# A change to a kernel

A Trainium2 kernel in raw Bass. Each change is traced through the code before it is run; then its result is given, and at the end why.

## The inputs

From the reference program:

~~~python
D_MODEL = 1024
BATCH = 1
SEQ = 256
DEPTH = 2
GRID_W = 64
NA_HEADS = 4
NA_HEAD_DIM = 64
NA_KH = 8
NA_KW = 16
NA_QB = 16
MLA_HEADS = 4
MLA_Q_LORA = 256
MLA_KV_LORA = 128
MLA_NOPE = 64
MLA_ROPE = 32
MLA_V = 64
GQA_HEADS = 8
GQA_KV_HEADS = 2
GQA_HEAD_DIM = 64
N_BRANCHES = 3
FFN_HIDDEN = -(-8 * D_MODEL // (3 * 256)) * 256
Q_BLOCK = 128
ROPE_THETA = 10000.0
AXIAL_THETA = 10000.0
NORM_EPS = 1e-6
N_MOD = 6
DEPTH_2 = 1
LRU_WIDTH = 512
LRU_BLOCKS = 8
LRU_BLOCK_DIM = LRU_WIDTH // LRU_BLOCKS
LRU_C = 8.0
CONV_WIDTH = 4
GDN_HEADS = 4
GDN_DK = 128
GDN_DV = 128
GDN_CHUNK = 64
SB_HEADS = 8
SB_DH = 64
SB_BLOCK = 128
GLA_HEADS = 4
GLA_DK = 128
GLA_DV = 128
GLA_GATE_RANK = 16
GLA_TAU = 16.0
GLA_CHUNK = 16
N_BRANCHES_2 = 4
BRANCH_WIDTH = 512
N_EXPERTS = 16
N_GROUPS = 4
EXPERTS_PER_GROUP = N_EXPERTS // N_GROUPS
TOP_K = 2
D_EXPERT = 512
LN_EPS = 1e-5
DN_ALPHA = (2 * DEPTH_2) ** 0.25
DN_BETA = (8 * DEPTH_2) ** -0.25
D_IN = sum(IN_SPLITS)
_drawn_inputs = setup_inputs
def setup_inputs(seed=0):
    out = dict(first_inputs(seed))
    for name, value in second_inputs(seed + 1).items():
        if name != "x":
            out[name + "_2"] = value
    return out
def setup_inputs(seed=0):
    import zlib
    import numpy as np
    out = dict(_drawn_inputs(seed))
    spreads = {}
    factors = {'mla_q_norm_g': 3.308, 'gqa_q_norm_g': 8.0, 'gqa_k_norm_g': 3.313, 'gdn_norm_w_2': 2.757}
    for name, (base, spread) in spreads.items():
        noise = np.random.default_rng([zlib.crc32(name.encode()), seed]).standard_normal(out[name].shape)
        drawn = base * np.exp(spread * noise) if base else spread * noise
        out[name] = __import__('jax').numpy.asarray(drawn.astype(out[name].dtype))
    for name, factor in factors.items():
        out[name] = (out[name] * factor).astype(out[name].dtype)
    return out
~~~

## The kernel

This version passes the check below. Parts that the changes do not touch are left out, as marked.

~~~python
import numpy as np
import concourse.bass as bass
from concourse import mybir
from contextlib import ExitStack
P = 128
D = 1024
S = 256
TILES = S // P
KD = D // P
DEPTH = 2
EPS = 1e-6
LN_EPS = 1e-5
# ... lines 13 to 64 left out
def new_sem(nc, name):
    return nc.alloc_semaphore(name + LAYER[0])
class Count:
    def __init__(self, nc, name):
        self.sem = new_sem(nc, name)
        self.n = 0
def done(eng, ins, s):
    ins.then_inc(s.sem, 1)
    s.n += 1
    eng.wait_ge(s.sem, s.n)
# ... lines 75 to 77 left out
class Ring:
    def __init__(self, nc, name, raw, pair, units, scaled=(), scale=None, acc=None, pieces=None):
# ... lines 80 to 82 left out
        self.landed = [new_sem(nc, f"{name}_landed{s}") for s in range(self.depth)]
        self.hi_done = new_sem(nc, f"{name}_hi_done")
        self.lo_done = new_sem(nc, f"{name}_lo_done")
        self.used = new_sem(nc, f"{name}_units_used")
        self.value, count = [], [0] * self.depth
        for n, parts in enumerate(units):
            count[n % self.depth] += 16 * len(parts)
            self.value.append(count[n % self.depth])
# ... lines 91 to 94 left out
        if scaled:
            self.acc_step = Count(nc, f"{name}_acc_step")
            self.reduced = new_sem(nc, f"{name}_acc_reduced")
            self.acc_left = new_sem(nc, f"{name}_acc_left")
# ... lines 99 to 105 left out
    def feed(self, sp, through):
        for n in range(self.issued, min(through + self.depth + 1, len(self.units))):
            if n >= self.depth:
                sp.wait_ge(self.lo_done, n - self.depth + 1)
            for at, k, width, c0, c1, src in self.units[n]:
                dst = self.raw[:, n % self.depth, at:at + k * width].rearrange("p (k n) -> p k n", k=k)[:, :, c0:c1]
                sp.dma_start(dst, src).then_inc(self.landed[n % self.depth], 16)
# ... lines 113 to 155 left out
    def view(self, n, part, k, width, at=0):
        return self.pair[:, self.order[n] % self.pairs, part, at:at + k * width].rearrange("p (k n) -> p k n", k=k)
# ... lines 158 to 163 left out
def program(nc, A, OUT):
    es = ExitStack()
    with es:
        def sb(name, shape, stack=es, dtype=FP):
            return stack.enter_context(nc.sbuf_tensor(name + LAYER[0], shape, dtype))
# ... lines 169 to 187 left out
        half_set = new_sem(nc, "half_set")
        strips_written = new_sem(nc, "na_strips_written")
        strips = nc.dram_tensor("na_bias_strips", [DEPTH, 64, 4, 7 * 64], FP, kind="Internal").ap()
# ... lines 191 to 193 left out
        class Turn:
            def __init__(self, tag, src, pair, scale=None, bias=None, flat=None, bank0=4):
                self.tag, self.src, self.pair, self.scale, self.bias, self.flat, self.bank0 = \
                    tag, src, pair, scale, bias, flat, bank0
                self.turned, self.hi_out, self.lo_out, self.flat_out = (
                    new_sem(nc, f"{tag}_{n}") for n in ("turned", "hi_out", "lo_out", "flat_out"))
# ... lines 200 to 241 left out
        class Norm:
# ... lines 243 to 275 left out
            def vector(self, dve):
                if self.add is not None:
                    for q in range(4):
                        t, cut = q // 2, slice((q % 2) * 512, (q % 2) * 512 + 512)
                        done(dve, nc.vector.tensor_tensor(self.tmp[:, q % 2, :], ps[4 + q][:, :], self.add[:, cut], ALU.mult),
                             self.added)
                        done(dve, nc.vector.tensor_tensor(x[:, t, cut], x[:, t, cut], self.tmp[:, q % 2, :], ALU.add),
# ... lines 283 to 301 left out
        class Ada:
# ... lines 303 to 321 left out
            def leave(self, dve, bank):
# ... lines 323 to 326 left out
                dst, add = self.plan[g](i)
                src = ps[bank][:, :] if self.ring.pieces[g] == 2 else ps[bank][:, 0:8]
                nc.vector.tensor_tensor(dst, src, add, ALU.add).then_inc(self.ring.acc_left, 1)
# ... lines 330 to 338 left out
        def products(ring, job, out, pe=None, ready=None):
# ... lines 340 to 353 left out
        def project(tag, ring, jobs, banks=8, extra=None, pace=4, norm=None, ada=None, ada_banks=(6, 7)):
            extra = extra or {}
# ... lines 356 to 358 left out
            for g, job in enumerate(jobs):
# ... lines 360 to 365 left out
                job.left = ((act_out if job.act else dve_out).sem, n_out[job.act])
            def shape(job, g):
                return ps[g % banks][:, 0:job.width if job.kind == "tok" else S]
# ... lines 369 to 383 left out
            with nc.Block() as block:
                @block.sync
                def _(sp):
                    if "sync_first" in extra:
                        extra["sync_first"](sp)
                    ring.feed(sp, ring.ahead(jobs[-1].unit, look))
                    if "sync" in extra:
                        extra["sync"](sp)
                @block.tensor
                def _(pe):
                    if norm is not None:
                        norm.tensor(pe)
                    for g, job in enumerate(jobs):
# ... lines 397 to 400 left out
                        if g >= banks:
                            pe.wait_ge(*jobs[g - banks].left)
                        fresh = norm is not None and job.k0 + job.k > max((j.k0 + j.k for j in jobs[:g]), default=0)
                        ins = products(ring, job, shape(job, g), pe, norm.ready if fresh else None)
# ... lines 405 to 407 left out
                    if "tensor" in extra:
                        extra["tensor"](pe)
                @block.scalar
                def _(act):
                    if norm is not None:
                        norm.scalar(act)
                    drain(act, True, act_out)
                    if "scalar" in extra:
                        extra["scalar"](act)
                @block.vector
                def _(dve):
                    if norm is not None:
                        norm.vector(dve)
                    drain(dve, False, dve_out, extra["vector"](dve) if "vector" in extra else None)
                    while ada is not None and ada.done_dve < ada.done_pe:
                        ada.leave(dve, ada_banks[ada.done_dve % 2])
                if norm is not None or "gpsimd" in extra:
                    @block.gpsimd
                    def _(pool):
                        if norm is not None:
                            norm.gpsimd(pool)
                        if "gpsimd" in extra:
                            extra["gpsimd"](pool)
        class Beside:
            def __init__(self, tag, ring, jobs, banks):
                self.ring, self.jobs, self.banks = ring, jobs, banks
                self.out_sem = {act: new_sem(nc, f"{tag}_{'act' if act else 'dve'}_out") for act in (True, False)}
                self.summed = new_sem(nc, f"{tag}_summed")
                self.issued, self.gone = 0, {True: 0, False: 0}
                n_summed, n_out = 0, {True: 0, False: 0}
                for job in jobs:
# ... lines 439 to 442 left out
                    job.left = (self.out_sem[job.act], n_out[job.act])
            def bank(self, g):
                job = self.jobs[g]
                return ps[self.banks[g % len(self.banks)]][:, 0:job.width if job.kind == "tok" else S]
            def multiply(self, pe, n):
                for g in range(self.issued, min(self.issued + n, len(self.jobs))):
# ... lines 449 to 451 left out
                    if g >= len(self.banks):
                        pe.wait_ge(*self.jobs[g - len(self.banks)].left)
# ... lines 454 to 462 left out
        def copy_out(act, dst):
            return lambda src: nc.scalar.activation(dst, src, ACT.Copy) if act else nc.vector.tensor_copy(dst, src)
        def split_fm(tag, src, pair, chunks):
            hi_done = new_sem(nc, f"{tag}_hi")
# ... lines 467 to 480 left out
        def gated_hidden(tag, ring, units, blocks, gain, norm=None, ada=None, sync_first=None):
# ... lines 482 to 484 left out
            with ExitStack() as st:
# ... lines 486 to 488 left out
                gated, multiplied, acted, turned, hi_out, lo_out, chain = (Count(nc, f"{tag}_{n}") for n in
                    ("gated", "multiplied", "acted", "turned", "hi_out", "lo_out", "dve_step"))
                reduced_in = [0] * (blocks + 1)
                with nc.Block() as block:
# ... lines 493 to 498 left out
                    def _(pe):
                        def hidden(n, up):
# ... lines 501 to 503 left out
                            for t in range(TILES):
                                first = n == 0 and up == 0 and t == 0 and norm is not None
                                ins = products(ring, Job(gu(n, up), "tok", t, 256, True, None),
                                               ps[up][:, t * 256:(t + 1) * 256], pe, norm.ready if first else None)
# ... lines 508 to 529 left out
                        if norm is not None:
                            norm.tensor(pe)
# ... lines 532 to 545 left out
                    def _(act):
                        if norm is not None:
                            norm.scalar(act)
                        for n in range(blocks):
# ... lines 550 to 553 left out
                            nc.scalar.activation(flat(sig[:, :, :]), ps[0][:, :], ACT.Sigmoid).then_inc(gated.sem, 1)
# ... lines 555 to 563 left out
                    def _(dve):
                        if norm is not None:
                            norm.vector(dve)
                        for n in range(blocks):
                            ring.lo(dve, ring.ahead(gu(n, 0), 2))
                            dve.wait_ge(gated.sem, n + 1)
# ... lines 570 to 596 left out
                    if norm is not None:
                        @block.gpsimd
                        def _(pool):
                            norm.gpsimd(pool)
# ... lines 601 to 606 left out
        def hidden_units(blocks, gate, up, down):
            units = []
            for n in range(blocks):
                units += [[(0, 8, 256, 0, 256, gate(n))], [(0, 8, 256, 0, 256, up(n))]]
                if n:
                    units.append([(0, 2, D, 0, D, down(n - 1))])
            units.append([(0, 2, D, 0, D, down(blocks - 1))])
# ... lines 614 to 630 left out
        def layers():
# ... lines 632 to 635 left out
            def add(unit):
                units.append(unit)
# ... lines 638 to 644 left out
            def ada_next(pending):
                unit = next(pending, None)
                if unit is not None:
                    scaled.append(add(unit))
            groups = []
            def pending_ada(js):
                for l, j in js:
                    groups.append((l, j))
                    yield from ada_units(l, j)
            def layer_units(l, beside_proj, beside_gates, beside_ffn):
                w = {"proj": [], "gates": [], "branch": [], "out": []}
                p = pending_ada(beside_proj)
                for c0 in range(0, 1952, 256):
                    w["proj"].append(add_cols("w_in", l, c0, min(c0 + 256, 1952)))
                    ada_next(p)
                p = pending_ada(beside_gates)
                for b in range(12):
                    w["gates"].append(add_cols("w_in", l, 1952 + 256 * b, 2208 + 256 * b))
                    if b >= 7:
                        ada_next(p)
                for nb in range(2):
                    n0, n1 = 512 * nb, 512 * nb + 512
                    def part(name, row, k):
                        return (row * 512, k, 512, 0, 512, cols(name, l, n0, n1))
                    w["branch"].append((add([part("w_br_na", 0, 2), part("w_br_mla", 2, 2)]),
                                        add([part("w_br_gqa", 0, 4)])))
                for nb in range(4):
                    w["out"].append(add_cols("w_out", l, 256 * nb, 256 * nb + 256))
# ... lines 673 to 675 left out
                def down(n):
                    w["dn"].append(add([(0, 2, D, 0, D, A["ffn_w_down"][l, 256 * n:256 * n + 256, :]
# ... lines 678 to 680 left out
                for n in range(n_hidden):
                    pair = []
                    for up in range(2):
                        c0 = FFN * up + 256 * n
                        pair.append(add_cols("ffn_w_gate_up", l, c0, c0 + 256))
                        if many or (up and n in (1, 3, 5, 7)):
                            ada_next(p)
                    w["gu"].append(pair)
# ... lines 689 to 697 left out
            with ExitStack() as st:
# ... lines 699 to 721 left out
                rows_loaded = new_sem(nc, "gate_rows_loaded")
# ... lines 723 to 727 left out
                def make_strips(sp, l):
                    for h in range(4):
                        src = bass.AP(A["na_rpb"].tensor, (l * 4 + h) * 465 + 4 * 31 + 15, [[31, 7], [-1, 64], [1, 64]])
                        dst = strips[l, :, h, :].rearrange("q (r c) -> r q c", r=7)
                        sp.dma_start(dst, src).then_inc(strips_written, 16)
                setup(ring, silu_c, cols_l, load_gate_row, rows_loaded)
                for l in range(DEPTH):
                    LAYER[0] = f"_{l}"
                    w = where[l]
                    first_sem = new_sem(nc, "layer_sems_from")
# ... lines 738 to 742 left out
                    with ExitStack() as s2:
# ... lines 744 to 747 left out
                        norm = Norm("ffn", s2, ring, w["gu"][0][0], Gf[l], mods[l][:, 24:32])
# ... lines 749 to 753 left out
                        gated_hidden("ffnh", ring, (lambda n, up, w=w: w["gu"][n][up], lambda n, w=w: w["dn"][n]), n_hidden,
                                     lambda n, t: None, norm=norm, ada=ada, sync_first=rows_ahead)
                    last_sem = new_sem(nc, "layer_sems_to")
# ... lines 757 to 759 left out
        def setup(ring, silu_c, cols_l, load_gate_row, rows_loaded):
            with ExitStack() as st:
                raw = [sb(f"raw_rows_{l}", [P, P], st) for l in range(DEPTH)]
                sg = sb("sigmoid_c", [P, 8], st)
                tables_in, x_in, small, turned, copied, squashed, silud = (new_sem(nc, f"setup_{n}") for n in
# ... lines 765 to 814 left out
        def attention(l, ring, w, col, mod, gain, gate_rows, ada, rows_loaded, make_strips, sg3, o_tok):
            v, a = nc.vector, nc.scalar
            with ExitStack() as s3:
# ... lines 818 to 822 left out
                bias_loaded, gains_loaded, lora_loaded = (new_sem(nc, n) for n in
# ... lines 824 to 827 left out
                for b in range(4):
                    act = b % 2 == 0
                    jobs.append(Job(w["proj"][b // 2], "fm", b % 2, S, act, copy_out(act, na_qk[:, b, :])))
                for u in range(6):
                    width = 160 if u == 5 else 256
                    for t in range(TILES):
                        act = t == 0
                        jobs.append(Job(w["proj"][2 + u], "tok", t, width, act,
# ... lines 836 to 851 left out
                with ExitStack() as s4:
                    norm = Norm("mix", s4, ring, w["proj"][0], gain, mod[:, 0:8],
                                add=gate_rows[:, 1, :] if l else None, middle=None if l else FirstAda(ring, ada),
                                scale_ready=None if l else (ada.step.sem, 1))
                    project("proj", ring, jobs, banks=6, norm=norm, ada=ada,
                            extra={"sync_first": feed_first, "sync": load_small})
# ... lines 858 to 875 left out
                for h in range(4):
                    base = 64 * (h % 2)
                    heads.append((na_qk[base:base + 64, h // 2, :], na_qk[base:base + 64, 2 + h // 2, :],
                                  (lambda h: lambda kt: p1[:, kt, VA + 64 * h:VA + 64 * h + 64])(h), 64 ** -0.5,
                                  na_bias[:, :, h, :, :].rearrange("p t r c -> p t (r c)")))
                for h in range(4):
                    heads.append((mT[:, 0, h, :], mT[:, 1, h, :], (lambda h: lambda kt: mla_v[:, kt, h, :])(h),
                                  96 ** -0.5, None))
                for h in range(8):
                    base, kv = 64 * (h % 2), h // 4
                    block_k = 4 if kv == h % 2 else 5
                    heads.append((gqaT[base:base + 64, h // 2, :], gqaT[base:base + 64, block_k, :],
                                  (lambda kv: lambda kt: p1[:, kt, VC + 64 * kv:VC + 64 * kv + 64])(kv), 64 ** -0.5, None))
                N = len(heads)
                gates = Beside("gates", ring, [Job(w["gates"][b], "tok", t, 256, True,
                               (lambda dst: lambda src: a.activation(dst, src, ACT.Tanh, scale=0.5))(
# ... lines 892 to 894 left out
                (biased, scored, maxed, expd, turned, copied, mixed, out, c_turned, c_out, lifted, m_turned, m_out,
                 g_turned, g_out, squares_summed) = (new_sem(nc, f"att_{n}") for n in
# ... lines 897 to 1058 left out
                                    dve.wait_ge(biased, 1)
                                done(dve, v.scalar_tensor_tensor(bias, src, scale, bias, ALU.mult, ALU.add), chain)
                                src = bias
                            done(dve, v.tensor_reduce(stat[:, i % 2, 1, :], src, AX, ALU.max), chain)
                            if i >= 2:
                                dve.wait_ge(out, i - 1)
                            v.tensor_scalar(stat[:, i % 2, 0, :], stat[:, i % 2, 1, :], -1.0 if bias is not None else -scale,
                                            None, ALU.mult).then_inc(maxed, 1)
                        def leave(n):
                            dve.wait_ge(expd, 2 * n + 2)
                            done(dve, v.reciprocal(stat[:, n % 2, 3, :], stat[:, n % 2, 2, :]), chain)
                            dve.wait_ge(mixed, n + 1)
                            v.tensor_tensor(o_tok[:, :, 64 * n:64 * n + 64],
                                            ps[2 + n % 2][:, 0:P].rearrange("p (t d) -> p t d", t=TILES),
                                            stat[:, n % 2, 3, :].unsqueeze(2).broadcast_to([P, TILES, 64]),
                                            ALU.mult).then_inc(out, 1)
                        prep = prepare()
                        next(prep)
                        for i in range(N + 1):
                            if i < N:
                                top(i)
                            for g in gates_in(i):
                                if g % 2 == 0:
                                    ring.lo(dve, ring.ahead(gates.jobs[g].unit, 2))
                                if g in (3, 4, 6, 7, 9, 11):
                                    next(prep)
                            if i >= 1:
                                leave(i - 1)
                        while ada.done_dve < ada.done_pe:
                            ada.leave(dve, 5)
                    @block.scalar
                    def _(act):
                        def prepare():
                            for c in range(3):
                                act.wait_ge(c_turned, 3 if c == 2 else 2)
                                src = ps[4 + c // 2][:, (c % 2) * S:(c % 2 + 1) * S]
                                for t in range(TILES):
                                    ins = a.activation(cT[c][t], src[:, t * P:(t + 1) * P], ACT.Copy, scale=col[:, 64 + c:65 + c])
                                ins.then_inc(c_out, 1)
                            yield
                            for i in range(2):
                                for half in range(2):
                                    act.wait_ge(m_turned, 2 * i + half + 1)
                                    a.activation(mT[:, i, 2 * half:2 * half + 2, :].rearrange("p b s -> p (b s)"),
                                                 ps[4 + half][0:96, :], ACT.Copy).then_inc(m_out, 1)
                                yield
                            for b in range(3):
                                act.wait_ge(g_turned, b + 1)
                                a.activation(gqaT[:, 2 * b:2 * b + 2, :].rearrange("p b s -> p (b s)"), ps[4 + b % 2][:, :],
                                             ACT.Copy).then_inc(g_out, 1)
                                yield
                        def exps(i):
                            scale, bias = heads[i][3:5]
                            act.wait_ge(maxed, i + 1)
                            if i >= 2:
                                act.wait_ge(turned, i - 1)
                            for t in range(TILES):
                                src = ps[i % 2][:, t * S:(t + 1) * S] if bias is None else bias[:, t, :]
                                a.activation(prob[:, i % 2, t, :], src, ACT.Exp, bias=stat[:, i % 2, 0, t:t + 1],
                                             scale=scale if bias is None else 1.0,
                                             accum_out=stat[:, i % 2, 2, t:t + 1]).then_inc(expd, 1)
                        def copy(n):
                            act.wait_ge(turned, n + 1)
                            if n >= 2:
                                act.wait_ge(mixed, n - 1)
                            a.activation(probT[:, n % 2, :, :].rearrange("p k s -> p (k s)"), ps[2 + n % 2][:, :],
                                         ACT.Copy).then_inc(copied, 1)
                        prep = prepare()
                        for i in range(N + 1):
                            if i >= 1:
                                copy(i - 1)
                            if i < N:
                                exps(i)
                            for g in gates_in(i):
                                if g % 2 == 0:
                                    ring.hi(act, ring.ahead(gates.jobs[g].unit, 2))
                                gates.leave(act, True, g + 1)
                                if g in (4, 9, 10, 13, 14, 15):
                                    next(prep)
        def merge(ring, w, gates, o_tok, gain):
# ... lines 1139 to 1145 stand in the diff
                jobs = []
                for nb in range(2):
                    cut = slice(nb * 512, nb * 512 + 512)
                    for b, (c0, k, u, at) in enumerate(chunks):
                        for t in range(TILES):
                            def out(src, t=t, b=b, cut=cut):
                                gate = gates[:, t, b * D + cut.start:b * D + cut.stop]
# ... lines 1153 to 1164 stand in the diff
                    for t in range(TILES):
                        cut = slice(nb * 256, nb * 256 + 256)
                        def out(src, t=t, cut=cut):
                            done(nc.vector, nc.vector.scalar_tensor_tensor(part[:, t, 0:256], src, 0.5, gain[:, cut],
                                                                           ALU.mult, ALU.mult), step)
                            return nc.vector.tensor_tensor(x[:, t, cut], x[:, t, cut], part[:, t, 0:256], ALU.add)
                        jobs.append(Job(w["out"][nb], "tok", t, 256, False, out))
                project("out", ring, jobs, banks=4, norm=OnlyTurn(ring, mT, w["out"][0]))
        class OnlyTurn:
            def __init__(self, ring, turn, first):
                self.ring, self.turn, self.first = ring, turn, first
            def tensor(self, pe):
                self.turn.tensor(pe)
            def scalar(self, act):
                self.ring.hi(act, self.first)
                for b in range(4):
                    self.turn.scalar(act, b)
            def vector(self, dve):
                self.ring.lo(dve, self.first)
                for b in range(4):
                    self.turn.vector(dve, b)
            def gpsimd(self, pool):
                pass
            def ready(self, pe, c):
                self.turn.ready(pe, c)
        def add_ffn(gate):
            with ExitStack() as st:
                tmp = sb("ffn_add_tmp", [P, 2, 512], st)
                step = Count(nc, "ffn_add_step")
                with nc.Block() as block:
                    @block.vector
                    def _(dve):
                        for q in range(4):
                            t, cut = q // 2, slice((q % 2) * 512, (q % 2) * 512 + 512)
                            done(dve, nc.vector.tensor_tensor(tmp[:, q % 2, :], ps[4 + q][:, :], gate[:, cut], ALU.mult), step)
                            done(dve, nc.vector.tensor_tensor(x[:, t, cut], x[:, t, cut], tmp[:, q % 2, :], ALU.add), step)
        def transpose_block(tag, src, dst):
            turned, out = Count(nc, f"{tag}_turned"), new_sem(nc, f"{tag}_out")
            with nc.Block() as block:
                @block.tensor
                def _(pe):
                    for b in range(4):
                        for k in (2 * b, 2 * b + 1):
                            for t in range(TILES):
                                ins = nc.tensor.transpose(ps[b][:, (k % 2) * S + t * P:(k % 2) * S + (t + 1) * P],
                                                          src[:, t, k * P:(k + 1) * P], ident)
                        ins.then_inc(turned.sem, 1)
                @block.scalar
                def _(act):
                    for b in (0, 2):
                        act.wait_ge(turned.sem, b + 1)
                        nc.scalar.activation(dst[:, 2 * b:2 * b + 2, :].rearrange("p b s -> p (b s)"), ps[b][:, :],
                                             ACT.Copy).then_inc(out, 1)
                @block.vector
                def _(dve):
                    for b in (1, 3):
                        dve.wait_ge(turned.sem, b + 1)
                        nc.vector.tensor_copy(dst[:, 2 * b:2 * b + 2, :].rearrange("p b s -> p (b s)"),
                                              ps[b][:, :]).then_inc(out, 1)
        def second_part():
            def cols(name, c0, c1):
                return A[name][0, :, c0:c1].rearrange("(k p) n -> p k n", p=P)
            units = []
            def unit(name, c0, c1, k=KD):
                units.append([(0, k, c1 - c0, 0, c1 - c0, cols(name, c0, c1))])
                return len(units) - 1
            def unit_pair(name, c0):
                return [unit(name, c0, c0 + 256), unit(name, c0 + 256, c0 + 512)]
            U_A = unit_pair("w_in_2", 0)
            U_QKV = [unit_pair("w_in_2", 512 + 512 * i) for i in range(3)]
            U_GGATE = unit_pair("w_in_2", 2056)
            U_MERGE = [unit("w_in_2", 6168 + 256 * i, 6424 + 256 * i) for i in range(16)]
            U_SB = [unit_pair("w_in_2", 2568 + 512 * i) for i in range(3)]
            U_LGATE = unit_pair("w_in_2", 5656)
            U_GLA = [unit_pair("w_in_2", 4104 + 512 * i) for i in range(3)]
            U_BR = len(units)
            for n in range(4):
                for nb in range(2):
                    units.append([(0, 4, 512, 0, 512, A["w_branch_2"][0, n, :, 512 * nb:512 * nb + 512]
                                   .rearrange("(k p) n -> p k n", p=P))])
# ... lines 1245 to 1250 left out
            for e in range(N_EXPERTS):
                for n in range(2):
                    expert_units += [[(0, 8, 256, 0, 256, expert_half(name, e, n))] for name in ("w_gate_2", "w_up_2")]
                for nb in range(2):
                    expert_units.append([(0, 4, 512, 0, 512, A["w_down_2"][0, e, :, 512 * nb:512 * nb + 512]
# ... lines 1256 to 1263 left out
            mixer_sem = new_sem(nc, "mixer_sems_from")
# ... lines 1265 to 1268 left out
            clear_semaphores(mixer_sem, new_sem(nc, "mixer_sems_to"))
            with ExitStack() as st:
# ... lines 1271 to 1278 left out
                router_loaded = new_sem(nc, "router_loaded")
# ... lines 1280 to 1292 left out
                with nc.If(n_most > P):
                    for engine in (nc.tensor, nc.vector, nc.scalar, nc.gpsimd, nc.sync):
                        engine.nop()
# ... lines 1296 to 1301 left out
            with nc.Block() as block:
                @block.sync
                def _(sp):
                    stored = new_sem(nc, "stored")
                    sp.dma_start(OUT.rearrange("o (t p) d -> p (o t) d", p=P), x[:, :, :]).then_inc(stored, 16)
                    sp.wait_ge(stored, 16)
        def scaled_add(tag, factor):
            step = Count(nc, f"{tag}_added")
            with nc.Block() as block:
                @block.vector
                def _(dve):
                    for q in range(4):
                        t, cut = q // 2, slice((q % 2) * 512, (q % 2) * 512 + 512)
                        signal(nc.vector.scalar_tensor_tensor(x[:, t, cut], x[:, t, cut], factor, ps[4 + q][:, :],
                                                              ALU.mult, ALU.add), step)
        def layer_norm(tag, gain_name, bias_name, load_ahead=None):
            with ExitStack() as st:
                rows = sb(f"{tag}_rows", [P, 2, D], st)
                junk = sb(f"{tag}_junk", [P, TILES, D], st)
                loaded = new_sem(nc, f"{tag}_rows_loaded")
# ... lines 1322 to 1352 left out
        def router(w, bias, loaded, comb, chosen):
            with ExitStack() as st:
# ... lines 1355 to 1363 left out
                with nc.Block() as block:
# ... lines 1365 to 1378 left out
                    def _(dve):
# ... lines 1380 to 1395 left out
                        for i, (a, b) in enumerate(pairs):
                            dst = gs[:, :, :] if i == 0 else g1[:, :, :]
                            do(v.tensor_tensor(dst, e[:, :, :, a], e[:, :, :, b], ALU.add))
# ... lines 1399 to 1415 left out
        def sparse_experts(ring, comb, chosen, key, rest, most, most_int, st):
# ... lines 1417 to 1427 left out
            counted, x_hi, step = new_sem(nc, "slots_counted"), new_sem(nc, "x3_hi"), Count(nc, "slot_step")
# ... lines 1429 to 1454 left out
            picked, picked_act, picked_dve, sigd, acted, turned, a_hi, a_lo, o_hi, o_lo, scattered, chain = (
                new_sem(nc, f"moe_{n}") for n in ("picked", "picked_act", "picked_dve", "sig", "acted", "turned",
# ... lines 1457 to 1459 left out
            with nc.Block() as block:
# ... lines 1461 to 1464 left out
                def _(pe):
                    def pick(n):
# ... lines 1467 to 1473 left out
                        for part in range(2):
                            for t in range(TILES):
                                ins = nc.tensor.matmul(ps[3][:, part * S:(part + 1) * S], xP[:, part, t, c * P:(c + 1) * P],
# ... lines 1477 to 1489 left out
                    def scatter(e):
                        pe.wait_ge(o_lo, 2 * e + 2)
                        for t in range(TILES):
                            for nb in range(2):
                                for part in range(2):
                                    ins = nc.tensor.matmul(ps[4 + 2 * t + nb][:, :], GT[:, e % 2, t * P:(t + 1) * P],
                                                           oP[:, part, nb * 512:(nb + 1) * 512],
                                                           start=e == 0 and part == 0, stop=e == N - 1 and part == 1)
# ... lines 1498 to 1540 left out
                def picked_out(eng, n):
# ... lines 1542 to 1544 left out
                    dst, src = gathered[(n // 8) % 2][:, :, n % 8, :], ps[3][:, :].rearrange("p (h s) -> p h s", h=2)
                    if n % 2 == 0:
                        a.activation(dst, src, ACT.Copy).then_inc(picked_act, 1)
                    else:
                        v.tensor_copy(dst, src).then_inc(picked_dve, 1)
# ... lines 1550 to 1577 left out
                def _(dve):
# ... lines 1579 to 1597 left out
                    for e in range(N):
# ... lines 1599 to 1611 left out
                        for nb in range(2):
                            ring.lo(dve, u + 6 + nb)
                            cut = slice(nb * 512, (nb + 1) * 512)
                            dve.wait_ge(o_hi, 2 * e + nb + 1)
                            v.tensor_tensor(oP[:, 1, cut], ps[nb][:, :], oP[:, 0, cut].bitcast(FP),
                                            ALU.subtract).then_inc(o_lo, 1)
        def mixer(ring, s1, U_A, U_QKV, U_GGATE, U_MERGE, U_SB, U_GLA, U_LGATE, U_BR, U_OUT):
            v, a = nc.vector, nc.scalar
            yT = [None] * 4
            yT[0] = sb("y_lru", [P, 4, S], s1)
            yT[1] = sb("y_gdn", [P, 4, S], s1)
# ... lines 1623 to 1630 left out
            def fm_jobs(pair, dst, at=0, func=None):
                def out(b, act):
                    d = dst[:, at + b, :]
# ... lines 1634 to 1636 left out
            def tok_jobs(pair, dst):
                return [Job(pair[i], "tok", t, 256, t == 0, copy_out(t == 0, dst[:, t, 256 * i:256 * i + 256]))
                        for i in range(2) for t in range(TILES)]
            with ExitStack() as s2:
# ... lines 1641 to 1647 left out
                cleared, w_ax_loaded = new_sem(nc, "lru_w_cleared"), new_sem(nc, "lru_w_loaded")
# ... lines 1649 to 1661 left out
                gain_loaded, raw_loaded, rest_loaded, tables_loaded = (new_sem(nc, n) for n in
# ... lines 1663 to 1684 left out
                small_done, small_out = new_sem(nc, "small_summed"), new_sem(nc, "small_out")
# ... lines 1686 to 1702 left out
                norm = Norm("final", s2, ring, U_A[0], row_gain=gain[:, :], late_gain=(gain_loaded, 16), junk=work_[:, 0, :])
                project("mix_in", ring, jobs, banks=7, norm=norm,
                        extra={"tensor": small_products, "scalar": small_copy, "gpsimd": clear,
# ... lines 1706 to 1712 left out
                silu_out = new_sem(nc, "gdn_silu")
                gdn_conv = [blocks4(i) for i in (1, 2, 3)]
                def convolve(dve):
                    def one(dst, src, w_cols, bias):
                        w3 = par[:, w_cols[3]:w_cols[3] + 1]
                        if bias is None:
                            ins = v.tensor_scalar(dst, src, w3, None, ALU.mult)
                        else:
                            ins = v.tensor_scalar(dst, src, w3, bias, ALU.mult, ALU.add)
                        done(dve, ins, conv)
                        yield
                        for k in range(3):
                            back = 3 - k
                            done(dve, v.scalar_tensor_tensor(dst[:, back:S], src[:, 0:S - back],
                                                             par[:, w_cols[k]:w_cols[k] + 1], dst[:, back:S],
# ... lines 1728 to 1739 left out
                jobs = [Job(U_MERGE[b], "tok", t, 256, True,
                            (lambda dst: lambda src: a.activation(dst, src, ACT.Sigmoid))(
                                merge_gates[:, t, 256 * b:256 * b + 256])) for b in range(16) for t in range(TILES)]
                n_first = 2 * 6
                project("merge_gates", ring, jobs[0:n_first], extra={"vector": convolve, "scalar": silus}, pace=10)
                beside = Beside("late_gates", ring, jobs[n_first:], (0, 1))
                lru(xc, blocks4, W, par, w_ax, yT[0], B_A, B_X, LAM)
                gdn(ring, beside, qkv, ggate, blocks4, W, tok8, hrow, par[:, GDN_N:GDN_N + 1], yT[1])
            yT[2] = sb("y_sb", [P, 4, S], s1)
            yT[3] = sb("y_gla", [P, 4, S], s1)
            with ExitStack() as s2:
# ... lines 1751 to 1754 left out
                with ExitStack() as s3:
# ... lines 1756 to 1761 left out
                    project("mix_in_2", ring, qkv_jobs(U_SB, sq, sk, sv) + fm_jobs(U_LGATE, lgate, 0, ACT.Silu))
                    stick_breaking(sq, sk, sv, yT[2], s3, ring, Beside("gla_in", ring, qkv_jobs(U_GLA, q, k, vt), (6, 7)))
                gla(q, k, vt, lgate, lrT, w_up, par, GLA_B, par[:, GLA_N:GLA_N + 1], yT[3], s2)
            with ExitStack() as s2:
                m = sb("mixer_sum", [P, TILES, D], s2)
                part = sb("mixer_part", [P, 512], s2)
                step = Count(nc, "mixer_step")
                yP = sb("mixer_pair", [P, 4, 2, 4, S], s2, FR)
                for n in range(4):
                    split_fm(f"mixer_split{n}", yT[n], yP[:, n, :, :, :], 4)
                jobs = []
                for n in range(4):
                    for nb in range(2):
                        for t in range(TILES):
                            def out(src, n=n, nb=nb, t=t):
                                gate = merge_gates[:, t, n * D + nb * 512:n * D + nb * 512 + 512]
                                dst = m[:, t, nb * 512:nb * 512 + 512]
                                if n == 0:
                                    return v.tensor_tensor(dst, src, gate, ALU.mult)
                                done(v, v.tensor_tensor(part[:, :], src, gate, ALU.mult), step)
                                return v.tensor_tensor(dst, dst, part[:, :], ALU.add)
                            jobs.append(Job(U_BR + 2 * n + nb, "tok", t, 512, False, out, k=4, lhs=yP[:, n, :, :, :],
                                            unit_width=512))
                project("mixer_merge", ring, jobs)
                jobs = []
                for nb in range(4):
                    for t in range(TILES):
                        cut = slice(nb * 256, nb * 256 + 256)
                        def out(src, t=t, cut=cut):
                            return v.scalar_tensor_tensor(x[:, t, cut], x[:, t, cut], ALPHA, src, ALU.mult, ALU.add)
                        jobs.append(Job(U_OUT + nb, "tok", t, 256, False, out))
                project("mixer_out", ring, jobs, banks=4, norm=OnlyTurn(ring, Turn("mixer_T", m, hP), U_OUT))
        def cols2(name, c0, c1):
            return A[name][0, :, c0:c1].rearrange("(k p) n -> p k n", p=P)
        def lru(xc, blocks4, W, par, w_ax, y, B_A, B_X, LAM):
# ... lines 1797 to 1800 left out
            with ExitStack() as st:
                cf = sb("lru_coef", [P, 4, 4], st)
                with nc.Block() as block:
# ... lines 1804 to 1811 left out
                    def _(act):
                        for i, (B, dst) in enumerate(((B_A, R), (B_X, I))):
                            act.wait_ge(summed.sem, i + 1)
                            for c in range(4):
                                ins = a.activation(blocks4(dst)[:, c, :], ps[2 * i + c // 2][:, (c % 2) * S:(c % 2 + 1) * S],
# ... lines 1817 to 1850 left out
        def head_norm(tag, oT, sqT, rsT, gain, gate, y):
            v, a = nc.vector, nc.scalar
            squared, summed, rooted, step = (Count(nc, f"{tag}_{n}") for n in ("squared", "summed", "rooted", "step"))
            with nc.Block() as block:
                @block.vector
                def _(dve):
                    done(dve, v.tensor_tensor(sqT, oT, oT, ALU.mult), squared)
                    for b in range(2):
                        cut = slice(512 * b, 512 * b + 512)
                        dve.wait_ge(summed.sem, b + 1)
                        done(dve, v.tensor_scalar(rsT[:, cut], ps[b][:, :], 1.0 / P, EPS, ALU.mult, ALU.add), step)
                    dve.wait_ge(rooted.sem, 1)
                    done(dve, v.reciprocal(rsT, rsT), step)
                    done(dve, v.scalar_tensor_tensor(y, oT, gain, gate, ALU.mult, ALU.mult), step)
# ... lines 1865 to 1875 left out
        def gdn(ring, beside, qkv, ggate, blocks4, W, tok8, hrow, gain, y):
# ... lines 1877 to 1884 left out
            with ExitStack() as st:
# ... lines 1886 to 1935 left out
                with nc.Block() as block:
# ... lines 1937 to 1972 left out
                    def _(dve):
# ... lines 1974 to 1991 left out
                        for b in range(2):
                            cut = slice(512 * b, 512 * b + 512)
                            do(v.tensor_tensor(W(AT)[:, cut], W(AN)[:, cut], ps[5 + b][:, :], ALU.mult))
                            do(v.tensor_tensor(W(ATT)[:, cut], W(DT)[:, cut], ps[1 + b][:, :], ALU.mult))
# ... lines 1996 to 1998 left out
                with nc.Block() as block:
# ... lines 2000 to 2004 left out
                    def _(dve):
# ... lines 2006 to 2010 left out
                        for dst, src, mask in ((U, AT, "level1_t"), (TN, AN, "level1")):
                            do(v.tensor_tensor(g8(W(dst)), g8(W(src)), const(mask).unsqueeze(1).broadcast_to(bc), ALU.mult))
                            do(v.tensor_tensor(g8(W(dst)), ident.unsqueeze(1).broadcast_to(bc), g8(W(dst)), ALU.subtract))
                        for n, s in enumerate(levels):
# ... lines 2015 to 2017 left out
                            for b in range(2):
                                cut = slice(512 * b, 512 * b + 512)
                                do(v.tensor_tensor(W(U)[:, cut], W(U)[:, cut], ps[4 + b][:, :], ALU.subtract))
                                if n < 4:
                                    do(v.tensor_tensor(W(TN)[:, cut], W(TN)[:, cut], ps[6 + b][:, :], ALU.subtract))
# ... lines 2023 to 2055 left out
                with nc.Block() as block:
# ... lines 2057 to 2072 left out
                    def _(act):
                        for n, (dst, bank, colq) in enumerate(((KBE, 0, BE), (VB, 2, BETA))):
                            act.wait_ge(mm.sem, n + 1)
                            for g in range(8):
                                done(act, a.activation(g8(W(dst))[:, g, :], ps[bank + g // 4][:, (g % 4) * P:(g % 4 + 1) * P],
# ... lines 2078 to 2095 left out
                with ExitStack() as s5:
                    state = W(10)[:, 0:512].rearrange("p (h d) -> p h d", h=4)
                    new = W(10)[:, 512:1024].rearrange("p (h d) -> p h d", h=4)
                    with nc.Block() as block:
# ... lines 2100 to 2116 left out
                        def _(pe):
                            for n in range(4):
                                t, b0 = n // 2, 64 * (n % 2)
                                cut = slice(64 * n, 64 * n + 64)
                                pe.wait_ge(step.sem, 1 + 5 * n)
                                for h in range(4):
                                    ins = nc.tensor.matmul(ps[0][b0:b0 + 64, h * P:(h + 1) * P], blocks4(WT)[:, h, cut],
# ... lines 2124 to 2126 left out
                                for h in range(4):
                                    g = 2 * h + t
                                    out = ps[2 + h][:, cut]
                                    nc.tensor.matmul(out, state[:, h, :], blocks4(QD)[:, h, cut], start=True, stop=False)
# ... lines 2131 to 2411 left out
~~~

## The check

Each version is built for the chip and then run in the instruction-level simulator with its race detector on. The run must end, and the outputs must be finite and agree with the reference within bounds. A version can fail by a data race, a semaphore race, a deadlock, NaN or inf, wrong values, a read of memory that it has not written, or a refusal by the build. The simulator fills memory that was never written with NaN and refuses most reads of bytes that still belong to an earlier tile.

## Change 1, to the kernel above

~~~diff
--- before.py
+++ after.py
@@ -1139,7 +1139,9 @@
             chunks = ((0, 2, 0, 0), (2, 2, 0, 1024), (4, 4, 1, 0))
             with ExitStack() as st:
                 m = sb("merge_sum", [P, TILES, D], st)
-                part = sb("merge_part", [P, 2, 512], st)
+                part = sb("merge_part", [P, 4, 512], st)
+                gated, summed_m = new_sem(nc, "merge_gated"), new_sem(nc, "merge_summed")
+                turns = []
                 yP = sb("merge_pair", [P, 2, 8, S], st, FR)
                 step = Count(nc, "merge_step")
                 yT = Turn("merge_o", o_tok, yP)
@@ -1153,12 +1155,24 @@
                                 dst = m[:, t, cut]
                                 if b == 0:
                                     return nc.vector.scalar_tensor_tensor(dst, gate, 1.0, src, ALU.add, ALU.mult)
-                                done(nc.vector, nc.vector.scalar_tensor_tensor(part[:, t, :], gate, 1.0, src,
-                                                                               ALU.add, ALU.mult), step)
-                                return nc.vector.tensor_tensor(dst, dst, part[:, t, :], ALU.add)
+                                i = len(turns)
+                                turns.append(dst)
+                                if i >= 4:
+                                    nc.vector.wait_ge(summed_m, i - 3)
+                                nc.vector.scalar_tensor_tensor(part[:, i % 4, :], gate, 1.0, src, ALU.add,
+                                                               ALU.mult).then_inc(gated, 1)
+                                return nc.vector.nop()
                             jobs.append(Job(w["branch"][nb][u], "tok", t, 512, False, out, last=b >= 1 and t == 1,
                                             k=k, lhs=yP, at=at, k0=c0, unit_width=512))
-                project("branch", ring, jobs, banks=4, norm=OnlyTurn(ring, yT, w["branch"][0][0]))
+                def sums(pool):
+                    for i in range(8):
+                        nb, t = i // 4, i % 2
+                        cut = slice(nb * 512, nb * 512 + 512)
+                        pool.wait_ge(gated, i + 1)
+                        if i % 4 >= 2:
+                            pool.wait_ge(summed_m, i - 1)
+                        pool.tensor_tensor(m[:, t, cut], m[:, t, cut], part[:, i % 4, :], ALU.add).then_inc(summed_m, 1)
+                project("branch", ring, jobs, banks=4, extra={"gpsimd": sums}, norm=OnlyTurn(ring, yT, w["branch"][0][0]))
                 mT = Turn("merge_m", m, hP)
                 jobs = []
                 for nb in range(4):
~~~

### Trace

1. The hunks, in order.
 - `part` grows from `[P, 2, 512]` to `[P, 4, 512]`. Semaphores `merge_gated` and `merge_summed` and the list `turns` appear.
 - In `out`, for b of 1 or 2, the DVE product goes to `part[:, i % 4, :]` and increments `gated`. The add into `m` leaves the DVE, and `out` returns `nc.vector.nop()`.
 - `sums` runs on the Pool queue: eight adds into `m`, each incrementing `summed_m`. `project("branch", ...)` gets `extra={"gpsimd": sums}`, still with `banks=4`.

2. Job numbering. The loops run nb, then b, then t, giving 12 jobs, all with act False, so all leave through the DVE.
 - nb=0: jobs 0,1 are b=0; 2,3 are b=1; 4,5 are b=2.
 - nb=1: jobs 6,7 are b=0; 8,9 are b=1; 10,11 are b=2.
 - `ps[g % banks]` gives jobs 0,4,8 bank 0; 1,5,9 bank 1; 2,6,10 bank 2; 3,7,11 bank 3.
 - Index i counts jobs 2,3,4,5,8,9,10,11 as 0 to 7. `sums` uses nb = i//4 and t = i%2: i=0 is nb 0, t 0; i=3 is nb 0, t 1; i=7 is nb 1, t 1. These match the jobs.

3. Does a Pool add read `part` too early? i=0 waits `gated` >= 1, raised by the product itself. i=5 waits for 6 and i=7 for 8. Only the eight products raise `gated`, all on one queue. Each add sits behind its own product, so this closes.

4. Is a slot overwritten before the Pool has read it? Slot 0 is written at i=0 and i=4. At i=4 the DVE waits `summed_m` >= 1, meaning add 0 is done. i=5 waits for 2 and i=7 for 4. Increments ride on the adds, and the Trainium skill's GPSIMD reference says completion of a Pool write means that the data has landed. Closed by `nc.vector.wait_ge(summed_m, i - 3)`.

5. Does the Pool read `m` before the b=0 product has written it? Job 0 writes `m[:, 0, 0:512]` and job 2 raises `gated` to 1. Both run on the DVE, a strict FIFO, with job 0 first. Add 4 waits for `gated` 5, from job 8, after job 6 wrote `m[:, 0, 512:1024]`. The write of `m` precedes each awaited product, so this closes.

6. Two adds on the same half of `m`: i=0 and i=2 are both t 0, nb 0. At i=2 the Pool waits `summed_m` >= 1; i=3 waits for 2, i=6 for 5, i=7 for 6. i=4 touches a different half. The Pool chain is ordered by `pool.wait_ge(summed_m, i - 1)`.

7. Can the two queues block each other? The DVE at i=4 needs add 0, which needs only product 0. The DVE at i=7 needs add 3, which needs product 3 and add 1. Every dependency points backward, so there is no cycle.

8. Legality. The Pool operands are `m` and `part`, both fp32 SBUF, with 512 elements each; no PSUM operand reaches the Pool. The gpsimd body exists because `norm` is not None and the extra is present; `OnlyTurn.gpsimd` is `pass`. Growth of `part` is 2 x 512 x 4 = 4096 bytes per partition. The total and the semaphore count depend on omitted lines and cannot be formed.

9. What signals PE that a bank has been emptied? `job.left = ((act_out if job.act else dve_out).sem, n_out[job.act])` is a count, and PE runs `pe.wait_ge(*jobs[g - banks].left)` before reuse. The count belongs to the value that `out` returns; the line attaching it in `drain` is left out, but the interface returns an instruction for that signal. Formerly the returned instruction was the final add, issued after `done(...)` had waited for the PSUM-reading product. Both that wait and that engine instruction are gone. Now b=1 and b=2 return a nop.

10. Does the nop's increment cover the product before it? The product reads `src`, a whole 512-column bank, and raises only `gated`. The Trainium skill's PSUM page states that a nop is handled on the sequencer, which waits for earlier instructions only to be dispatched, so its increment may fire while the engine work is in flight. PE never waits on `gated`.

11. Bank reuse by hand, with one DVE count per job. Job 4 waits for count 1 and job 5 for 2, from jobs 0 and 1, real products. Job 6 (bank 2) waits for 3, raised by the nop of job 2. Job 7 (bank 3) waits for 4, the nop of job 3. Job 8 (bank 0) waits for 5, the nop of job 4, while `scalar_tensor_tensor(part[:, 2, :], ..., src)` may still read bank 0. Job 9 waits for 6, the nop of job 5. Jobs 10 and 11 wait for 7 and 8, from jobs 6 and 7, real products again.

12. Could another wait order job 8 behind the read of job 4? A `ring.lo` on the DVE could cover it if issued after that product and awaited by PE. Jobs 6 to 9 share `w["branch"][1][0]`, whose low half must be ready before job 6, and the placement in `drain` is left out. Job 6 might be covered that way; for jobs 8 and 9 the same unit gives no fresh wait. `summed_m` is seen only by Pool and DVE. No printed line closes bank 0 or bank 1.

13. Does the mixture of nop and product increments also blur the count? If the left-out `drain` does not wait after each job, the nop of job 2 could pass the completion of job 1, letting the wait for 2 be met early. That is a semaphore-order form of the same fault; the concrete conflict is a PE write against a DVE read of one bank.

14. Weighing: slots, Pool ordering and indices all close. The bank release on `return nc.vector.nop()` does not: a PSUM data race is forecast, visible if the detector treats nop as sequencer-only. Treating it as in order behind the product would let the version pass. The semaphore form ranks second, unseen space last.

Verdict before the run: it fails with a data race (chance of passing: 30 in 100).

### Result

The version failed with a data race.

~~~text
PsumBankConflict: PSUM bank conflict (core 0): PE WRITE(bank2) and the earlier DVE READ(bank2) both use PSUM bank 2, partitions 0-31, and nothing orders them: the earlier instruction is DVE instruction #209 and engine PE is only synchronized with DVE instructions through #208.
Prior Instruction I-2566 : DVE TensorScalarPtr wait:S[branch_summed_0]>=3 out=[dt.float32@merge_part_0_set:[[2048, 128], [1, 512]]] in=[dt.float32@branch_gates_0_set+1024:[[6144, 128], [1, 512]], 1, dt.float32@bank2_set:[[512, 128], [1, 512]]] op0=AluOpType.add reverse0=False op1=AluOpType.mult reverse1=False apply_transpose=False is_tensor_scalar_addr=False is_scalar_tensor_tensor=True is_tensor_tensor_scan=False negate_second_output=False  update:S[merge_gated_0]++1
Current Instruction I-2471 :  PE Matmult wait:S[branch_dve_out_0]>=3 out=[dt.float32@bank2_set:[[512, 128], [1, 512]]] in=[dt.float32r@layer_split_set+4096:[[12288, 128], [1, 512]], dt.float32r@merge_pair_0_set:[[4096, 128], [1, 128]]] start_tensor_calc=True stop_tensor_calc=False tile_size=(128, 128) tile_position=(0, 0) 
~~~

## Trying a fix

Steps 9 to 11 found this. The waiting matmul is job 6 on `bank2`; `branch_dve_out_0` >= 3 is met by job 2's nop. Job 2's product, DVE #209, updates only `merge_gated_0`. The returned instruction must be the product, making its completion release the bank.

~~~diff
--- before.py
+++ after.py
@@ -1141,5 +1141,5 @@
                 m = sb("merge_sum", [P, TILES, D], st)
                 part = sb("merge_part", [P, 4, 512], st)
-                gated, summed_m = new_sem(nc, "merge_gated"), new_sem(nc, "merge_summed")
+                summed_m = new_sem(nc, "merge_summed")
                 turns = []
                 yP = sb("merge_pair", [P, 2, 8, S], st, FR)
@@ -1160,7 +1160,6 @@
                                 if i >= 4:
                                     nc.vector.wait_ge(summed_m, i - 3)
-                                nc.vector.scalar_tensor_tensor(part[:, i % 4, :], gate, 1.0, src, ALU.add,
-                                                               ALU.mult).then_inc(gated, 1)
-                                return nc.vector.nop()
+                                return nc.vector.scalar_tensor_tensor(part[:, i % 4, :], gate, 1.0, src, ALU.add,
+                                                                      ALU.mult)
                             jobs.append(Job(w["branch"][nb][u], "tok", t, 512, False, out, last=b >= 1 and t == 1,
                                             k=k, lhs=yP, at=at, k0=c0, unit_width=512))
@@ -1169,5 +1168,5 @@
                         nb, t = i // 4, i % 2
                         cut = slice(nb * 512, nb * 512 + 512)
-                        pool.wait_ge(gated, i + 1)
+                        pool.wait_ge(*jobs[2 + i + 2 * nb].left)
                         if i % 4 >= 2:
                             pool.wait_ge(summed_m, i - 1)
~~~

Every DVE job now returns its PSUM-reading product, as b=0 already did, so `job.left` marks a finished read. The Pool waits on the same pairs: jobs 2 to 5, then 8 to 11, giving counts 3 to 6 and 9 to 12. One semaphore fewer is needed. The remaining risks are the left-out `drain` and a complaint over `summed_m`, whose Pool waits skip one add, or over `m` at the block's end. Chance of passing: 83 in 100.

The patched version passed the check.

The pass confirms that the returned product orders PE's reuse of the banks and that the Pool's waits on `job.left` suffice; it was not run on a chip. The patch cures the fault: the adds stay on the Pool and the four slots stay. "The returned instruction must be the product" is too strong: by the rule on nops, a DVE wait for `gated` ahead of the nop would also order the release.

## Why change 1 failed

The deciding rule is the Trainium skill's (PSUM page): a nop's increment may fire once earlier instructions are dispatched, so the update belongs on the producing instruction. Before the change, `done(...)` waited for the product ahead of the returned add. A chip is exposed too: by the skill, PE writing a bank × quadrant that VectorE reads raises `PSUM_COLLISION` and can spoil data. No run on a chip was made.

The trace in hindsight. The forecast was right, and steps 9 to 11 decided it. Step 12 rested on left-out lines of `drain` when it said that job 6 "might be covered that way". The message settles this doubt: no unseen wait covers job 6. The same fault at jobs 7, 8 and 9 is likely but not shown, since the report names one pair only. The count fault that step 13 considered has no place in the patched version, where each of the 12 jobs returns a DVE compute instruction. Step 8's open space question is settled by that version, which keeps `[P, 4, 512]` and is built.

To carry over. When an add moves to another engine and a nop is returned in its place, check which instruction now raises the count that frees the PSUM bank. That increment can ride on the instruction that reads the bank, ride on a drain behind it, or come after a wait for it; on a nop with neither a drain nor a wait before it, it does not cover the read.
